# Intra-chunk attention scores and causal masking in the HGRN mixer: one matmul and one masked copy per block

A Trainium2 kernel in Tile, reviewed for correctness before it was run.

## The reference

~~~python
import jax, jax.numpy as jnp
from jax import lax
import numpy as np
D_MODEL = 2048
BATCH = 1
SEQ = 512
DEPTH = 1
CHUNK = 64
Q_BLOCK = 128
D_MIX = D_MODEL
HGRN_WIDTH = D_MIX // 2
HGRN_DK = 128
HGRN_HEADS = HGRN_WIDTH // HGRN_DK
HGRN_DV = HGRN_WIDTH // HGRN_HEADS
FOX_WIDTH = D_MIX - HGRN_WIDTH
FOX_HEAD_DIM = 128
FOX_HEADS = FOX_WIDTH // FOX_HEAD_DIM
D_FF = ((8 * D_MODEL // 3 + 255) // 256) * 256
CONV_WIDTH = 3
EPS = 1e-6
FOX_GATE_BIAS_OFFSET = 2.0
IN_SIZES = (HGRN_HEADS * HGRN_DK, HGRN_HEADS * HGRN_DK, HGRN_WIDTH, HGRN_WIDTH,
            FOX_WIDTH, FOX_WIDTH, FOX_WIDTH, FOX_HEADS)
D_IN = sum(IN_SIZES)
kernel_name = "hymba_hgrn2_fox_convffn_block"
def rmsnorm(x, gain):
    x32 = x.astype(jnp.float32)
    y = x32 * lax.rsqrt(jnp.mean(x32 * x32, axis=-1, keepdims=True) + EPS) * gain.astype(jnp.float32)
    return y.astype(x.dtype)
def gla_chunkwise(q, k, v, logf):
    B, H, L, DK = q.shape
    DV = v.shape[-1]
    N = L // CHUNK
    r = lambda t: t.reshape(B, H, N, CHUNK, t.shape[-1])
    q, k, v, logf = r(q), r(k), r(v), r(logf)
    b = jnp.cumsum(logf, axis=-2)
    b_last = b[..., -1:, :]
    q_dec = q * jnp.exp(b)
    k_dec = k * jnp.exp(-b)
    k_end = k * jnp.exp(b_last - b)
    mask = jnp.tril(jnp.ones((CHUNK, CHUNK), dtype=bool))
    attn = jnp.einsum('bhnck,bhnsk->bhncs', q_dec, k_dec)
    attn = jnp.where(mask, attn, 0.0)
    o_intra = jnp.einsum('bhncs,bhnsv->bhncv', attn, v)
    chunk_decay = jnp.exp(b_last[..., 0, :])
    def step(S, xs):
        qd, ke, vv, dc = xs
        o = jnp.einsum('bhck,bhkv->bhcv', qd, S)
        S = dc[..., None] * S + jnp.einsum('bhck,bhcv->bhkv', ke, vv)
        return S, o
    xs = (jnp.moveaxis(q_dec, 2, 0), jnp.moveaxis(k_end, 2, 0),
          jnp.moveaxis(v, 2, 0), jnp.moveaxis(chunk_decay, 2, 0))
    S0 = jnp.zeros((B, H, DK, DV), jnp.float32)
    _, o_inter = lax.scan(step, S0, xs)
    o = o_intra + jnp.moveaxis(o_inter, 0, 2)
    return o.reshape(B, H, L, DV)
def hgrn2_mixer(q, f_logit, inp, g, lb, norm_gain):
    B, L, _ = q.shape
    dt = q.dtype
    heads = lambda t, d: t.reshape(B, L, HGRN_HEADS, d).transpose(0, 2, 1, 3).astype(jnp.float32)
    qh = heads(q, HGRN_DK) * (HGRN_DK ** -0.5)
    zh = heads(f_logit, HGRN_DK)
    vh = heads(inp, HGRN_DV)
    lbh = lb.astype(jnp.float32).reshape(HGRN_HEADS, HGRN_DK)[None, :, None, :]
    f = lbh + (1.0 - lbh) * jax.nn.sigmoid(zh)
    kh = 1.0 - f
    o = gla_chunkwise(qh, kh, vh, jnp.log(f))
    o = o * lax.rsqrt(jnp.mean(o * o, axis=-1, keepdims=True) + EPS) * norm_gain.astype(jnp.float32)
    o = o * jax.nn.silu(heads(g, HGRN_DV))
    return o.transpose(0, 2, 1, 3).reshape(B, L, HGRN_WIDTH).astype(dt)
def fox_mixer(q, k, v, f_logit, gate_bias):
    B, L, _ = q.shape
    dt = q.dtype
    heads = lambda t: t.reshape(B, L, FOX_HEADS, FOX_HEAD_DIM).transpose(0, 2, 1, 3)
    qh, kh, vh = heads(q), heads(k), heads(v)
    logf = jax.nn.log_sigmoid(f_logit.astype(jnp.float32) + gate_bias.astype(jnp.float32))
    c = jnp.cumsum(logf, axis=1).transpose(0, 2, 1)
    scale = FOX_HEAD_DIM ** -0.5
    kpos = jnp.arange(L)
    def one_block(blk):
        start = blk * Q_BLOCK
        qb = lax.dynamic_slice_in_dim(qh, start, Q_BLOCK, axis=2)
        cb = lax.dynamic_slice_in_dim(c, start, Q_BLOCK, axis=2)
        s = jnp.einsum('bhqd,bhkd->bhqk', qb, kh).astype(jnp.float32) * scale
        s = s + cb[..., :, None] - c[..., None, :]
        qpos = start + jnp.arange(Q_BLOCK)
        s = jnp.where(kpos[None, :] <= qpos[:, None], s, -jnp.inf)
        p = jax.nn.softmax(s, axis=-1)
        return jnp.einsum('bhqk,bhkd->bhqd', p.astype(vh.dtype), vh)
    out = lax.map(one_block, jnp.arange(L // Q_BLOCK))
    out = out.transpose(1, 0, 3, 2, 4).reshape(B, L, FOX_WIDTH)
    return out.astype(dt)
def conv_ffn(h, w_gate, w_up, conv_w, conv_b, w_down):
    L = h.shape[1]
    a = h @ w_gate
    a_pad = jnp.pad(a, ((0, 0), (CONV_WIDTH - 1, 0), (0, 0)))
    a = sum(conv_w[j] * a_pad[:, j:j + L] for j in range(CONV_WIDTH)) + conv_b
    return (jax.nn.silu(a) * (h @ w_up)) @ w_down
def setup_inputs(seed: int = 0) -> dict:
    key = jax.random.key(seed)
    ks = jax.random.split(key, 16)
    nrm = lambda k, shape, s: jax.random.normal(k, shape, jnp.float32) * s
    return {
        'x': nrm(ks[0], (BATCH, SEQ, D_MODEL), 1.0),
        'norm1_gain': 1.0 + nrm(ks[1], (DEPTH, D_MODEL), 0.02),
        'w_in': nrm(ks[2], (DEPTH, D_MODEL, D_IN), D_MODEL ** -0.5),
        'hgrn_lb_param': nrm(ks[3], (DEPTH + 1, HGRN_HEADS * HGRN_DK), 0.5),
        'hgrn_norm_gain': 1.0 + nrm(ks[4], (DEPTH, HGRN_DV), 0.02),
        'fox_gate_bias': FOX_GATE_BIAS_OFFSET + nrm(ks[5], (DEPTH, FOX_HEADS), 0.1),
        'w_out': nrm(ks[6], (DEPTH, D_MIX, D_MODEL), D_MIX ** -0.5),
        'norm2_gain': 1.0 + nrm(ks[7], (DEPTH, D_MODEL), 0.02),
        'w_ffn_gate': nrm(ks[8], (DEPTH, D_MODEL, D_FF), D_MODEL ** -0.5),
        'w_ffn_up': nrm(ks[9], (DEPTH, D_MODEL, D_FF), D_MODEL ** -0.5),
        'ffn_conv_w': nrm(ks[10], (DEPTH, CONV_WIDTH, D_FF), CONV_WIDTH ** -0.5),
        'ffn_conv_b': nrm(ks[11], (DEPTH, D_FF), 0.02),
        'w_ffn_down': nrm(ks[12], (DEPTH, D_FF, D_MODEL), D_FF ** -0.5),
        'final_norm_gain': 1.0 + nrm(ks[13], (D_MODEL,), 0.02),
    }
def reference(x, norm1_gain, w_in, hgrn_lb_param, hgrn_norm_gain, fox_gate_bias, w_out,
              norm2_gain, w_ffn_gate, w_ffn_up, ffn_conv_w, ffn_conv_b, w_ffn_down,
              final_norm_gain):
    split_points = [int(v) for v in np.cumsum(IN_SIZES)[:-1]]
    lb_all = jnp.cumsum(jax.nn.softmax(hgrn_lb_param.astype(jnp.float32), axis=0), axis=0)
    for l in range(DEPTH):
        h = rmsnorm(x, norm1_gain[l])
        proj = h @ w_in[l]
        q_a, f_a, i_a, g_a, q_b, k_b, v_b, f_b = jnp.split(proj, split_points, axis=-1)
        o_a = hgrn2_mixer(q_a, f_a, i_a, g_a, lb_all[l], hgrn_norm_gain[l])
        o_b = fox_mixer(q_b, k_b, v_b, f_b, fox_gate_bias[l])
        x = x + jnp.concatenate([o_a, o_b], axis=-1) @ w_out[l]
        h = rmsnorm(x, norm2_gain[l])
        x = x + conv_ffn(h, w_ffn_gate[l], w_ffn_up[l], ffn_conv_w[l], ffn_conv_b[l], w_ffn_down[l])
    return rmsnorm(x, final_norm_gain)
_drawn_inputs = setup_inputs
def setup_inputs(seed=0):
    import zlib
    import numpy as np
    out = dict(_drawn_inputs(seed))
    spreads = {}
    factors = {'norm1_gain': 2.73,
     'hgrn_norm_gain': 6.597,
     'fox_gate_bias': 3.868,
     'norm2_gain': 4.107,
     'ffn_conv_b': 6.111,
     'final_norm_gain': 2.776}
    for name, (base, spread) in spreads.items():
        noise = np.random.default_rng([zlib.crc32(name.encode()), seed]).standard_normal(out[name].shape)
        drawn = base * np.exp(spread * noise) if base else spread * noise
        out[name] = __import__('jax').numpy.asarray(drawn.astype(out[name].dtype))
    for name, factor in factors.items():
        out[name] = (out[name] * factor).astype(out[name].dtype)
    return out
~~~

## The kernel before

This version passed the check below.

~~~python
from contextlib import ExitStack, nullcontext
import concourse.bass as bass
import concourse.tile as tile
from concourse import mybir
from concourse._compat import with_exitstack
from concourse.masks import make_identity
F32 = mybir.dt.float32
F32R = mybir.dt.float32r
I32 = mybir.dt.int32
AF = mybir.ActivationFunctionType
ALU = mybir.AluOpType
AX = mybir.AxisListType
P = 128
T = 512
D = 2048
KT = D // P
NH = 8
FF = 5632
NF = FF // P
GF = 11
NG = NF // GF
EPS = 1e-6
SCALE = 128.0**-0.5
NEG = -1.0e30
RAW = 1024
LASTK = (11, 12, 4, 5, 6, 3, 7, 0, 1, 8, 2, 9, 10, 13, 14, 15)
PIECE = 512
NLATE = 4
ND = KT - NLATE
WOPEN = 4
FBW = 40
AHEAD = 2
WARM = 10
NPIECE_A = 72 * KT * P // PIECE
NPIECE_D = NF * KT * P // PIECE
QH = T // 2
KP = KT // 2
FORM = KP * P
LEAD = 2
SHIFT = 16
EVEN = 376
EVEN_CM = 24
EVEN_SM = 40
C_G1, C_G2, C_G3 = 0, 16, 32
C_LB = 48
C_HG = 64
C_CW = 65
C_CB = C_CW + 3 * NF
C_FB = C_CB + NF
N_C = C_FB + 1
@with_exitstack
def tile_hymba_block(ctx: ExitStack, tc: tile.TileContext, xT, wst, wgu, wdn, wfb, consts, out, out_t):
    nc = tc.nc
    v, s, pe, gp = nc.vector, nc.scalar, nc.tensor, nc.gpsimd
    pools = {}
    def opened(name, bufs, side="left", **kw):
        cm = tc.tile_pool(name=name, bufs=bufs, side=side, reuse_waits="tile", **kw)
        pools[name] = (cm, cm.__enter__())
        return pools[name][1]
    def closed(*names):
        for name in names:
            pools.pop(name)[0].__exit__(None, None, None)
    def shifted(n):
        opened("sh", 1).tile([P, n], F32, name="shift")
    cp = opened("cp", 1)
    sm = opened("sm", 2)
    ev = opened("ev", 1)
    ev.tile([P, EVEN_SM], F32, name="even_sm")
    mm = opened("mm", 4, space=bass.MemoryType.PSUM)
    mx = opened("mx", 4, space=bass.MemoryType.PSUM)
    pa = opened("pa", 32)
    wr = opened("wr", 2)
    wp = opened("wp", 4)
    even = opened("even", 1, "right")
    even.tile([P, EVEN], F32, name="even")
    cm = opened("cm", 1, "right")
    cm.tile([P, EVEN_CM], F32, name="even_cm")
    po = opened("po", 34, "right")
    px = opened("px", 16, "right")
    def A(dt=F32):
        return pa.tile([P, T], dt, name="at", tag="a")
    def O(dt=F32, shape=(P, T)):
        return po.tile(list(shape), dt, name="ot", tag="o")
    def X():
        return px.tile([P, T], F32, name="xt", tag="x")
    def MM():
        return mm.tile([P, T], F32, name="mmt", tag="mm")
    def MX():
        return mx.tile([P, T], F32, name="mxt", tag="mx")
    def f32(ap):
        return ap.bitcast(F32)
    con = cp.tile([P, N_C], F32, name="con")
    s.dma_start(out=con, in_=consts)
    ones = cp.tile([P, P], F32, name="ones")
    gp.memset(ones, 1.0)
    lead = sm.tile([P, 1], F32, name="lead")
    s.activation(lead, ones[:, 0:1], AF.Copy)
    warm = MX()
    for _ in range(WARM):
        pe.matmul(warm[:, 0:P], lhsT=ones, rhs=ones, start=True, stop=True)
    ident = cp.tile([P, P], F32, name="ident")
    make_identity(nc, ident)
    onesd = cm.tile([P, P], F32R, name="onesd")
    gp.memset(f32(onesd), 1.0 / P)
    epst = cp.tile([P, 1], F32, name="epst")
    gp.memset(epst, EPS)
    causal = cm.tile([P, P], F32, name="causal")
    gp.memset(causal, 1.0)
    gp.affine_select(out=causal, in_=causal, compare_op=ALU.is_ge, fill=0.0, base=0,
                     pattern=[[1, P]], channel_multiplier=-1)
    cmask = cm.tile([P, P], F32, name="cmask")
    gp.memset(cmask, 0.0)
    gp.affine_select(out=cmask, in_=cmask, compare_op=ALU.is_ge, fill=NEG, base=0,
                     pattern=[[-1, P]], channel_multiplier=1)
    class Stream:
        def __init__(self, src, npiece, wr, wp):
            self.src, self.npiece, self.wr, self.wp = src, npiece, wr, wp
            self.n = 0
            self.made = 0
            self.parts = {}
            self.pool = None
        def make(self):
            piece = self.made
            self.made += 1
            r, roff = divmod(piece * PIECE, RAW)
            if roff == 0:
                self.raw = self.wr.tile([P, RAW], F32, name="raw", tag="raw")
                width = PIECE if r == 0 else RAW
                for c in range(0, RAW, width):
                    nc.sync.dma_start(out=self.raw[:, c:c + width], in_=self.src[r, :, c:c + width])
            if self.pool is None:
                hi = self.wp.tile([P, PIECE], F32R, name="whi", tag="whi")
                lo = self.wp.tile([P, PIECE], F32R, name="wlo", tag="wlo")
            else:
                hi, lo = self.pool(F32R), self.pool(F32R)
            src = self.raw[:, roff:roff + PIECE]
            queue_ends[:] = [s.activation(hi, src, AF.Copy),
                             v.tensor_tensor(lo, src, f32(hi), op=ALU.subtract)]
            self.parts[piece] = (hi, lo)
        def piece(self, ahead):
            piece, off = divmod(self.n * P, PIECE)
            while self.made <= min(piece + ahead, self.npiece - 1):
                self.make()
            self.parts = {p: x for p, x in self.parts.items() if p >= piece}
            return *self.parts[piece], off
        def block(self, ahead=AHEAD):
            hi, lo, off = self.piece(ahead)
            self.n += 1
            return hi[:, off:off + P], lo[:, off:off + P]
        def four(self, ahead=AHEAD):
            hi, lo, _ = self.piece(ahead)
            self.n += 4
            return hi, lo
    queue_ends = []
    ws = Stream(wst, NPIECE_A, wr, wp)
    side = []
    def run(e):
        while e[1] <= 0:
            n = next(e[0], None)
            if n is None:
                side.remove(e)
                break
            e[1] = n
    def start(gen):
        side.append([gen, 0])
        run(side[-1])
    def step():
        for e in list(side):
            e[1] -= 1
            run(e)
    def finish():
        while side:
            step()
    last_mm = []
    def mms(ps, blocks, hs, first=True, last=True, ts=slice(0, T)):
        n = len(blocks)
        for i, (k, a, b) in enumerate(blocks):
            xh, xl = hs[k]
            pe.matmul(ps, lhsT=a, rhs=xh[:, ts], start=(first and i == 0), stop=False)
            pe.matmul(ps, lhsT=a, rhs=xl[:, ts], start=False, stop=False)
            last_mm[:] = [pe.matmul(ps, lhsT=b, rhs=xh[:, ts], start=False, stop=(last and i == n - 1))]
    def unit(ps, ks, hs, first=True, last=True):
        for i, k in enumerate(ks):
            mms(ps, [(k, *ws.block())], hs, first and i == 0, last and i == len(ks) - 1)
            step()
    def split(src, new, scale=None):
        hi, lo = new(F32R), new(F32R)
        if scale is None:
            s.activation(hi, src, AF.Copy)
            v.tensor_tensor(lo, src, f32(hi), op=ALU.subtract)
        else:
            s.activation(hi, src, AF.Copy, scale=scale)
            v.scalar_tensor_tensor(lo, src, scale, f32(hi), op0=ALU.mult, op1=ALU.subtract)
        return hi, lo
    def square_acc(acc, src, first, eng=v):
        if first:
            s.activation(acc, src, AF.Square)
        else:
            sq = sm.tile([P, T], F32, name="sq", tag="sq")
            sq = sq[:, 0:src.shape[1]]
            s.activation(sq, src, AF.Square)
            eng.tensor_tensor(acc, acc, sq, op=ALU.add)
    def rms_stats(accs, put, gap, behind=False):
        n = accs[0].shape[1]
        m = n // P
        yield gap
        st = MX()
        with tc.issue_after(last_mm[0].ins) if behind else nullcontext():
            for i in range(m):
                for j, acc in enumerate(accs):
                    pe.matmul(st[:, i:i + 1], lhsT=acc[:, i * P:(i + 1) * P], rhs=ones[:, 0:1],
                              start=(j == 0), stop=(j == len(accs) - 1))
        va = sm.tile([P, 4], F32, name="va")[:, 0:m]
        v.tensor_scalar(va, st[:, 0:m], 1.0 / D, EPS, op0=ALU.mult, op1=ALU.add)
        sd = sm.tile([P, 4], F32, name="sd")[:, 0:m]
        s.activation(sd, va, AF.Sqrt)
        r0 = sm.tile([P, 4], F32, name="r0")[:, 0:m]
        v.reciprocal(r0, sd)
        u = sm.tile([P, 4], F32, name="u")[:, 0:m]
        for i in range(m):
            r = r0[:, i:i + 1]
            v.tensor_scalar(u[:, i:i + 1], r, r, va[:, i:i + 1], op0=ALU.mult, op1=ALU.mult)
        v.tensor_scalar(u, u, -0.5, 1.5, op0=ALU.mult, op1=ALU.add)
        dg = sm.tile([P, T], F32, name="dg", tag="sq")[:, 0:n]
        for i in range(m):
            v.tensor_scalar(dg[:, i * P:(i + 1) * P], ident, u[:, i:i + 1], r0[:, i:i + 1],
                            op0=ALU.mult, op1=ALU.mult)
        yield min(gap, 8)
        bc = MX()
        pe.matmul(bc[:, 0:n], lhsT=ones, rhs=dg, start=True, stop=True)
        put(u, r0, bc[:, 0:n])
    hs = []
    acc1 = O()
    def load_x(k):
        xk = X()
        nc.sync.dma_start(out=xk, in_=xT[k * P:(k + 1) * P, :])
        hs.append(split(xk, A, con[:, C_G1 + k:C_G1 + k + 1]))
        return xk
    def v_unit(first=False):
        pss = [MM() for _ in range(4)]
        for k in range(KT):
            if first:
                before(k)
            hi, lo = ws.four(0 if first and k < 8 else AHEAD)
            xh, xl = hs[k]
            for i in range(4):
                ts = slice(i * P, (i + 1) * P)
                pe.matmul(pss[i], lhsT=xh[:, ts], rhs=hi, start=(k == 0), stop=False)
                pe.matmul(pss[i], lhsT=xl[:, ts], rhs=hi, start=False, stop=False)
                pe.matmul(pss[i], lhsT=xh[:, ts], rhs=lo, start=False, stop=(k == KT - 1))
                step()
            if first:
                after(k)
        return pss
    def v_out(pss):
        vt = []
        for i in range(4):
            t = X()
            if i % 2 == 0:
                s.activation(t, pss[i], AF.Copy, scale=rt1[:, i:i + 1])
            else:
                v.tensor_scalar_mul(t, pss[i], rt1[:, i:i + 1])
            vt.append(t)
        return vt
    def v_out_split(pss):
        vt = []
        for i in range(3):
            hi = px.tile([P, T], F32R, name="xt", tag="x")
            s.activation(hi, pss[i], AF.Copy, scale=rt1[:, i:i + 1])
            lo = px.tile([P, T], F32R, name="xt", tag="x")
            v.scalar_tensor_tensor(lo, pss[i], rt1[:, i:i + 1], f32(hi), op0=ALU.mult, op1=ALU.subtract)
            vt.append((hi, lo))
        t = X()
        v.tensor_scalar_mul(t, pss[3], rt1[:, 3:4])
        vt.append(t)
        return vt
    rt1 = cp.tile([P, 4], F32, name="rt1")
    R = cp.tile([P, T], F32, name="R", tag="R")
    def put1(u, r0, bc):
        v.tensor_tensor(rt1, u, r0, op=ALU.mult)
        s.activation(R, bc, AF.Copy)
    def before(k):
        for j in range(max(2 * k - 1, 0), min(2 * k + 1, KT)):
            xs.append(load_x(j))
        if k == 12:
            start(rms_stats([acc1], put1, 7))
    def after(k):
        js = range(16 * (k - 5) // 7, 16 * (k - 4) // 7) if 5 <= k < 12 else []
        if js:
            with tc.issue_after(queue_ends[0].ins), tc.issue_after(queue_ends[1].ins):
                for j in js:
                    square_acc(acc1, xs[j], j == 0)
    xs = []
    vts = v_out(v_unit(True))
    lbp = con[:, C_LB:C_LB + 16].rearrange("p (r h) -> p r h", r=2)
    lmx = cp.tile([P, NH], F32, name="lmx")
    v.tensor_tensor(lmx, lbp[:, 0, :], lbp[:, 1, :], op=ALU.max)
    le = cp.tile([P, 2, NH], F32, name="le")
    for r in range(2):
        v.tensor_tensor(le[:, r, :], lbp[:, r, :], lmx, op=ALU.subtract)
    s.activation(le, le, AF.Exp)
    v.tensor_tensor(lmx, le[:, 0, :], le[:, 1, :], op=ALU.add)
    v.reciprocal(lmx, lmx)
    lb = cp.tile([P, NH], F32, name="lb")
    v.tensor_tensor(lb, le[:, 0, :], lmx, op=ALU.mult)
    lc = cp.tile([P, NH], F32, name="lc")
    v.tensor_tensor(lc, le[:, 1, :], lmx, op=ALU.mult)
    nlc = cp.tile([P, NH], F32, name="nlc")
    v.tensor_scalar_mul(nlc, lc, -1.0)
    fst = O()
    gp.memset(fst, 0.0)
    scl = {}
    for nm in ("qm", "qi", "km", "ke"):
        scl[nm] = [cm.tile([P, 4, 2], F32, name=f"s{nm}{b}") for b in range(2)]
        for b in range(2):
            gp.memset(scl[nm][b], 1.0)
    oo = {}
    def until(st, name):
        while name not in st:
            yield 1
    def project(st, name):
        ps = MM()
        unit(ps, range(KT), hs)
        st[name] = ps
    def hgrn_mix(h, vt, st):
        hd = h % 4
        vs = slice(hd * P, (hd + 1) * P)
        yield from until(st, "z")
        z = O()
        v.tensor_tensor(z, st["z"], R, op=ALU.mult)
        s.activation(z, z, AF.Sigmoid)
        f = O()
        v.tensor_scalar(f, z, lc[:, h:h + 1], lb[:, h:h + 1], op0=ALU.mult, op1=ALU.add)
        v.tensor_scalar(z, z, nlc[:, h:h + 1], lc[:, h:h + 1], op0=ALU.mult, op1=ALU.add)
        fv = f.rearrange("p (c t) -> p c t", t=64)
        fs = fst.rearrange("p (c t) -> p c t", t=64)
        v.tensor_copy(fs[:, :, 0:1], fv[:, :, 0:1])
        v.memset(fv[:, :, 0:1], 0.0)
        e = O()
        v.tensor_tensor_scan(e, f, fst, 0.0, op0=ALU.mult, op1=ALU.add)
        ei = O()
        for b in range(2):
            v.reciprocal(ei[:, b * 256:(b + 1) * 256], e[:, b * 256:(b + 1) * 256])
        ev = e.rearrange("p (c b t) -> p c b t", b=2, t=64)
        eiv = ei.rearrange("p (c b t) -> p c b t", b=2, t=64)
        sq, si, sk, se = (scl[n][h % 2] for n in ("qm", "qi", "km", "ke"))
        v.tensor_copy(sq[:, :, 0:1], eiv[:, :, 0, 63:64])
        v.tensor_copy(si[:, :, 1:2], ev[:, :, 0, 63:64])
        v.tensor_copy(sk[:, :, 0:1], ev[:, :, 0, 63:64])
        v.tensor_tensor(se[:, :, 0:1], ev[:, :, 0, 63:64], ev[:, :, 1, 63:64], op=ALU.mult)
        v.tensor_copy(se[:, :, 1:2], ev[:, :, 1, 63:64])
        v.tensor_tensor(z, z, ei, op=ALU.mult)
        def scaled(src, sc):
            t = O()
            v.tensor_tensor(t.rearrange("p (c b t) -> p c b t", b=2, t=64),
                            src.rearrange("p (c b t) -> p c b t", b=2, t=64),
                            sc.unsqueeze(3).broadcast_to([P, 4, 2, 64]), op=ALU.mult)
            return t
        ke = scaled(z, se)
        km = scaled(z, sk)
        yield from until(st, "q")
        q = O()
        v.scalar_tensor_tensor(q, st["q"], SCALE, R, op0=ALU.mult, op1=ALU.mult)
        v.tensor_tensor(q, q, e, op=ALU.mult)
        qm = scaled(q, sq)
        qi = scaled(q, si)
        at = O()
        gp.memset(at, 0.0)
        yield 3
        pt = MX()
        for c in range(3):
            pe.transpose(pt[:, c * P:(c + 1) * P], ke[:, c * P:(c + 1) * P], ident)
        ket = O()
        s.activation(ket[:, 0:3 * P], pt[:, 0:3 * P], AF.Copy)
        yield 5
        pat = MX()
        for c in range(4):
            c0 = c * P
            pe.matmul(pat[:, c0 + 64:c0 + P], lhsT=km[:, c0:c0 + P], rhs=qm[:, c0 + 64:c0 + P],
                      start=True, stop=True)
            pe.matmul(pat[0:64, c0:c0 + 64], lhsT=km[:, c0:c0 + 64], rhs=qm[:, c0:c0 + 64], start=True, stop=True)
        av = at.rearrange("p (c t) -> p c t", t=P)
        pv = pat.rearrange("p (c t) -> p c t", t=P)
        ci = causal.bitcast(I32)
        for n, ts in ((P, slice(64, P)), (64, slice(0, 64))):
            v.copy_predicated(av[0:n, :, ts], ci[0:n, ts].unsqueeze(1).broadcast_to([n, 4, 64]), pv[0:n, :, ts])
        psu = MX()
        for c in range(3):
            pe.matmul(psu[:, c * P:(c + 1) * P], lhsT=ket[:, c * P:(c + 1) * P], rhs=vt[c][:, vs],
                      start=True, stop=True)
        S = O()
        s.activation(S[:, 0:P], psu[:, 0:P], AF.Copy)
        for c in range(1, 3):
            v.scalar_tensor_tensor(S[:, c * P:(c + 1) * P], S[:, (c - 1) * P:c * P], se[:, c, 0:1],
                                   psu[:, c * P:(c + 1) * P], op0=ALU.mult, op1=ALU.add)
        yield 6
        pout = MX()
        for c in range(4):
            cs = slice(c * P, (c + 1) * P)
            pe.matmul(pout[:, cs], lhsT=vt[c][:, vs], rhs=at[:, cs], start=True, stop=(c == 0))
            if c:
                pe.matmul(pout[:, cs], lhsT=S[:, (c - 1) * P:c * P], rhs=qi[:, cs], start=False, stop=True)
        osq = O()
        s.activation(osq, pout, AF.Square)
        parts = split(osq, O)
        yield 6
        pms = MX()
        for i, part in enumerate(parts):
            pe.matmul(pms, lhsT=onesd, rhs=part, start=(i == 0), stop=(i == 1))
        rs = O()
        s.activation(rs, pms, AF.Sqrt, bias=epst)
        for b in range(2):
            v.reciprocal(rs[:, b * 256:(b + 1) * 256], rs[:, b * 256:(b + 1) * 256])
        o = O()
        v.scalar_tensor_tensor(o, pout, con[:, C_HG:C_HG + 1], rs, op0=ALU.mult, op1=ALU.mult)
        yield from until(st, "gate")
        v.tensor_tensor(o, o, st["gate"], op=ALU.mult)
        oo[h] = o
    def hgrn_gate(st):
        yield from until(st, "g")
        g = O()
        v.tensor_tensor(g, st["g"], R, op=ALU.mult)
        sg = O()
        s.activation(sg, g, AF.Sigmoid)
        v.tensor_tensor(g, g, sg, op=ALU.mult)
        st["gate"] = g
    def hgrn(h, vt):
        st = {}
        start(hgrn_gate(st))
        start(hgrn_mix(h, vt, st))
        for name in "zqg":
            project(st, name)
    sel = cm.tile([FBW, NH], F32R, name="sel")
    cq = cm.tile([P, 4, NH], F32, name="cq")
    wfs, c2 = [], []
    def gate_weights():
        gp.memset(f32(sel), 0.0)
        s.activation(sel[0:NH], ident[0:NH, 0:NH], AF.Copy)
        s.activation(sel[32:FBW], ident[32:FBW, 32:FBW], AF.Copy)
        for i in range(2):
            raw = sm.tile([P, 8, NH], F32, name="wf")
            gp.dma_start(out=raw, in_=wfb[:, 8 * i:8 * i + 8])
            wf = O(F32R, (P, 8, FBW))
            gp.memset(f32(wf), 0.0)
            s.activation(wf[:, :, 0:NH], raw, AF.Copy)
            v.tensor_tensor(wf[:, :, 32:FBW], raw, f32(wf[:, :, 0:NH]), op=ALU.subtract)
            wfs.append(wf)
    def O8():
        return O(F32, (NH, T))
    def gates_mix(pf):
        lx = O8()
        s.activation(lx, pf[32:FBW], AF.Copy)
        v.tensor_tensor(lx, lx, pf[0:NH], op=ALU.add)
        yield 1
        v.tensor_tensor(lx, lx, R[0:NH], op=ALU.mult)
        yield 1
        v.tensor_scalar(lx, lx, con[0:NH, C_FB:C_FB + 1], None, op0=ALU.add)
        yield 1
        ex = O8()
        v.scalar_tensor_tensor(ex, lx, -1.0, lx, op0=ALU.mult, op1=ALU.max)
        yield 1
        s.activation(ex, ex, AF.Exp, scale=-1.0)
        v.tensor_scalar(lx, lx, 0.0, None, op0=ALU.min)
        yield 1
        dn = O8()
        v.tensor_scalar(dn, ex, 2.0, None, op0=ALU.add)
        yield 1
        v.reciprocal(dn, dn)
        yield 1
        v.tensor_tensor(ex, ex, dn, op=ALU.mult)
        yield 1
        s2 = O8()
        v.tensor_tensor(s2, ex, ex, op=ALU.mult)
        yield 1
        v.tensor_scalar_mul(dn, s2, 1.0 / 17)
        yield 1
        for n in (15, 13, 11, 9, 7, 5, 3):
            v.scalar_tensor_tensor(dn, dn, 1.0 / n, s2, op0=ALU.add, op1=ALU.mult)
            yield 1
        v.scalar_tensor_tensor(dn, dn, 1.0, ex, op0=ALU.add, op1=ALU.mult)
        yield 1
        v.scalar_tensor_tensor(lx, dn, -2.0, lx, op0=ALU.mult, op1=ALU.add)
        yield 1
        v.memset(dn, 1.0)
        yield 1
        cc = O8()
        v.tensor_tensor_scan(cc, dn, lx, 0.0, op0=ALU.mult, op1=ALU.add)
        yield 1
        yield 12
        pcq = MX()
        for i in range(4):
            pe.transpose(pcq[:, i * NH:(i + 1) * NH], cc[:, i * P:(i + 1) * P], ident[0:NH, 0:NH])
        c = O(F32R, (FBW, T))
        gp.memset(f32(c), 0.0)
        s.activation(c[0:NH], cc, AF.Copy)
        v.tensor_tensor(c[32:FBW], cc, f32(c[0:NH]), op=ALU.subtract)
        s.activation(cq, pcq[:, 0:4 * NH].rearrange("p (i h) -> p i h", h=NH), AF.Copy)
        c2.append(c)
    def gates():
        pf = MM()
        for k in range(KT):
            for i in range(2):
                pe.matmul(pf[0:FBW], lhsT=wfs[k // 8][:, k % 8], rhs=hs[k][i],
                          start=(k == 0 and i == 0), stop=(k == KT - 1 and i == 1))
        start(gates_mix(pf))
    for h in range(4):
        hgrn(h, vts)
    vts = v_out(v_unit())
    for h in range(4, 8):
        if h == 6:
            gate_weights()
        hgrn(h, vts)
    gates()
    def fox_mix(h, vt, st):
        hd = h % 4
        vs = slice(hd * P, (hd + 1) * P)
        yield from until(st, "k")
        kk = O()
        v.tensor_tensor(kk, st["k"], R, op=ALU.mult)
        kh, kl = split(kk, O)
        yield 4
        pcb = MX()
        pe.matmul(pcb, lhsT=sel[:, h:h + 1].broadcast_to([FBW, P]), rhs=c2[0], start=True, stop=True)
        cb = O()
        s.activation(cb, pcb, AF.Copy)
        yield from until(st, "q")
        q = O()
        v.scalar_tensor_tensor(q, st["q"], SCALE, R, op0=ALU.mult, op1=ALU.mult)
        qh, ql = split(q, O)
        pts = [(O(F32R), O(F32R)) for _ in range(3)]
        last = sm.tile([P, P], F32, name="last")
        def scores(i):
            n = (i + 1) * P
            sp = MX()
            if i == 0:
                pe.matmul(sp[:, 0:n], lhsT=q[:, 0:n], rhs=kk[:, 0:n], start=True, stop=True)
            else:
                mms(sp[:, 0:n], [(0, qh[:, i * P:n], ql[:, i * P:n])], [(kh, kl)], ts=slice(0, n))
            t = O()
            v.scalar_tensor_tensor(t[:, 0:n], sp[:, 0:n], cq[:, i, h:h + 1], cb[:, 0:n],
                                   op0=ALU.add, op1=ALU.subtract)
            v.tensor_tensor(t[:, i * P:n], t[:, i * P:n], cmask, op=ALU.add)
            nm = sm.tile([P, 1], F32, name="nm")
            v.reduce_max(nm, t[:, 0:n], axis=AX.X, negate=True)
            rs = sm.tile([P, 1], F32, name="rs")
            s.activation(t[:, 0:n], t[:, 0:n], AF.Exp, bias=nm, accum_out=rs)
            v.reciprocal(rs, rs)
            v.tensor_scalar_mul(t[:, 0:n], t[:, 0:n], rs)
            return t
        def turn(i, t):
            n = (i + 1) * P
            pp = MX()
            for j in range(i + 1):
                pe.transpose(pp[:, j * P:(j + 1) * P], t[:, j * P:(j + 1) * P], ident)
            for j in range(i + 1):
                src = pp[:, j * P:(j + 1) * P]
                if j == 3:
                    s.activation(last, src, AF.Copy)
                else:
                    cs = slice(i * P, n)
                    s.activation(pts[j][0][:, cs], src, AF.Copy)
                    v.tensor_tensor(pts[j][1][:, cs], src, f32(pts[j][0][:, cs]), op=ALU.subtract)
        yield 6
        ts = []
        for i in range(4):
            ts.append(scores(i))
            yield 3
            if i >= 1:
                turn(i - 1, ts[i - 1])
        yield 7
        turn(3, ts[3])
        yield 5
        pout = MX()
        for j in range(3):
            hi, lo = vt[j]
            mms(pout[:, j * P:T], [(0, hi[:, vs], lo[:, vs])], [pts[j]], first=(j == 0), last=False,
                ts=slice(j * P, T))
        pe.matmul(pout[:, 3 * P:T], lhsT=vt[3][:, vs], rhs=last, start=False, stop=True)
        o = O()
        s.activation(o, pout, AF.Copy)
        oo[NH + h] = o
    def fox(h, vt):
        st = {}
        start(fox_mix(h, vt, st))
        for name in "kq":
            project(st, name)
    for half in range(2):
        vts = v_out_split(v_unit())
        for h in range(4 * half, 4 * half + 4):
            fox(h, vts)
    dr = opened("dr", 1, space=bass.MemoryType.DRAM)
    x1d = dr.tile([KT, P, T], F32, name="x1d")
    actd = dr.tile([NF, 2, P, T], F32, name="actd")
    os_ = {}
    pss = [MM() for _ in range(WOPEN)]
    for ps in pss:
        for k in range(KT - 1):
            if k not in os_:
                os_[k] = split(oo[k], A)
            unit(ps, [k], os_, first=(k == 0), last=False)
    finish()
    os_[KT - 1] = split(oo[KT - 1], A)
    closed("px", "po", "cm")
    tt = opened("tt", 1, "right")
    xr = opened("xr", 1, "right")
    NAMES = ("b11", "n1", "b21", "n2", "b22", "n4", "t3")
    forms = {n: [] for n in NAMES}
    acc2 = tt.tile([P, T], F32, name="acc2")
    def form_tiles(pool, name, j):
        return [pool.tile([P, QH], F32R, name=f"{name}{c}{j}") for c in "hl"]
    early = {(n, j): form_tiles(tt, n, j) for n in NAMES[::-1] for j in range(KP - 1)[::-1]}
    def form(name, j, src):
        hi, lo = early[name, j] if j < KP - 1 else form_tiles(tl, name, j)
        s.activation(hi, src, AF.Copy)
        v.tensor_tensor(lo, src, f32(hi), op=ALU.subtract)
        forms[name].append((hi, lo))
    def temp():
        return xr.tile([P, QH], F32, name="tq", tag="tq", bufs=2)
    def first_forms(j, ha):
        b11, b12 = ha[:, 0:QH], ha[:, QH:T]
        form("b11", j, b11)
        n1 = temp()
        v.tensor_tensor(n1, b11, b12, op=ALU.subtract)
        form("n1", j, n1)
        return n1
    def other_forms(j, ha, hb, n1):
        b12, b21, b22 = ha[:, QH:T], hb[:, 0:QH], hb[:, QH:T]
        form("b21", j, b21)
        n2 = temp()
        v.scalar_tensor_tensor(n2, n1, -1.0, b22, op0=ALU.mult, op1=ALU.subtract)
        form("n2", j, n2)
        form("b22", j, b22)
        v.tensor_tensor(n2, n2, b21, op=ALU.add)
        form("n4", j, n2)
        t3 = temp()
        v.tensor_tensor(t3, b22, b12, op=ALU.subtract)
        form("t3", j, t3)
    hg = []
    def x1_out(d, ps):
        t = xr.tile([P, T], F32, name="xr", tag="xr")
        gp.dma_start(out=t, in_=xT[d * P:(d + 1) * P, :])
        v.tensor_tensor(t, t, ps, op=ALU.add)
        nc.sync.dma_start(out=x1d[d], in_=t)
        square_acc(acc2, t, d == 0)
        g = xr.tile([P, T], F32, name="hg", tag="hg", bufs=2)
        s.activation(g, t, AF.Copy, scale=con[:, C_G2 + d:C_G2 + d + 1])
        hg.append(g)
        if d == KT - 2:
            return
        if d == KT - 1:
            other_forms(KP - 1, hg[-2], hg[-1], n1_last)
        elif d % 2:
            other_forms(d // 2, hg[d - 1], hg[d], first_forms(d // 2, hg[d - 1]))
    for d, ps in enumerate(pss):
        unit(ps, [KT - 1], os_, first=False)
        x1_out(d, ps)
    for d in range(WOPEN, KT):
        ps = MM()
        unit(ps, range(KT) if d < KT - 1 else LASTK, os_)
        if d < KT - 1:
            x1_out(d, ps)
    closed("wp", "wr", "pa")
    tl = opened("tl", 1)
    n1_last = first_forms(KP - 1, hg[-1])
    R2 = cp.tile([P, T], F32, name="R2", tag="R")
    nR2 = tl.tile([P, T], F32, name="nR2")
    def put2(u, r0, bc):
        s.activation(R2, bc, AF.Copy)
        s.activation(nR2, bc, AF.Copy, scale=-1.0)
    wf = opened("wf", 8)
    shifted(SHIFT)
    wh = opened("wh", LEAD + 2)
    ORDER = ("a11", "s1", "a12", "s2", "s4", "a22", "s3")
    raw = {}
    def W():
        return wf.tile([P, FORM], F32, name="wq", tag="wq")
    def load(f, name, q, q2=None):
        if (f, name) not in raw:
            raw[f, name] = W()
        t = raw[f, name]
        nc.sync.dma_start(out=t, in_=wgu[f, q])
        if q2 is not None:
            gp.dma_start(out=t, in_=wgu[f, q2], accum_op=ALU.add)
    def loads(f):
        if f == 0:
            raw[f, "s3"] = W()
            load(f, "a11", 2)
            load(f, "s1", 0)
            load(f, "a22", 1)
            load(f, "a12", 3)
            load(f, "s3", 0, 2)
        else:
            load(f, "a11", 2)
            load(f, "s1", 0, 1)
            load(f, "a12", 3)
            load(f, "a22", 1)
            load(f, "s3", 0, 2)
    def add(f, name, into, y):
        t = raw[f, name] = raw.pop((f, into))
        v.tensor_tensor(t, t, raw[f, y], op=ALU.add)
    ready = {}
    def prepare(g):
        f, i = divmod(g, 7)
        if f >= NF or g in ready:
            return
        if i == 0 and f + 1 < NF:
            loads(f + 1)
        name = ORDER[i]
        if (f, name) == (0, "s1"):
            v.tensor_tensor(raw[f, name], raw[f, name], raw[f, "a22"], op=ALU.add)
        t = raw[f, name]
        hi = wh.tile([P, FORM], F32R, name="fhi", tag="fhi")
        lo = wh.tile([P, FORM], F32R, name="flo", tag="flo")
        s.activation(hi, t, AF.Copy)
        v.tensor_tensor(lo, t, f32(hi), op=ALU.subtract)
        ready[g] = (hi, lo)
        if name == "s1":
            add(f, "s2", "a11", "s1")
        if name == "s2":
            add(f, "s4", "s2", "a12")
    def product(g, ps, first=True):
        prepare(g + LEAD)
        hi, lo = ready.pop(g)
        rhs = forms[NAMES[g % 7]]
        for j in range(KP):
            a, b = hi[:, j * P:(j + 1) * P], lo[:, j * P:(j + 1) * P]
            th, tl = rhs[j]
            kw = {"skip_group_check": not first}
            pe.matmul(ps, lhsT=a, rhs=th, start=(first and j == 0), stop=False, **kw)
            pe.matmul(ps, lhsT=a, rhs=tl, start=False, stop=False, **kw)
            last_mm[:] = [pe.matmul(ps, lhsT=b, rhs=th, start=False, stop=(j == KP - 1), **kw)]
            step()
    def half(pool):
        return pool.tile([P, QH], F32, name="pq", tag="mm" if pool is mm else "mx")
    def G(name, shape=(P, T), dt=F32):
        return gt.tile(list(shape), dt, name=name, tag=name)
    def glu(f):
        cw = con[:, C_CW + 3 * f:C_CW + 3 * f + 3]
        g = 7 * f
        L, H = slice(0, QH), slice(QH, T)
        x, y, z, w = half(mm), half(mx), half(mm), half(mx)
        p1, p5, u2, u3 = (G(n, (P, QH)) for n in ("p1", "p5", "u2", "u3"))
        a, uu = G("a"), G("uu")
        product(g, x)
        s.activation(p1, x, AF.Copy)
        product(g + 1, z)
        s.activation(p5, z, AF.Copy)
        product(g + 2, x, first=False)
        s.activation(a[:, L], x, AF.Copy)
        product(g + 3, y)
        v.tensor_tensor(u2, p1, y, op=ALU.add)
        product(g + 4, z, first=False)
        v.tensor_tensor(a[:, H], u2, z, op=ALU.add)
        product(g + 5, w)
        product(g + 6, y, first=False)
        v.tensor_tensor(u3, p1, y, op=ALU.add)
        v.tensor_tensor(uu[:, H], u3, p5, op=ALU.add)
        v.tensor_tensor(uu[:, L], u3, w, op=ALU.subtract)
        v.tensor_tensor(a, a, R2, op=ALU.mult)
        t = G("t")
        s.activation(t, a, AF.Identity, scale=cw[:, 2:3], bias=con[:, C_CB + f:C_CB + f + 1])
        v.scalar_tensor_tensor(t[:, 1:T], a[:, 0:T - 1], cw[:, 1:2], t[:, 1:T], op0=ALU.mult, op1=ALU.add)
        v.scalar_tensor_tensor(t[:, 2:T], a[:, 0:T - 2], cw[:, 0:1], t[:, 2:T], op0=ALU.mult, op1=ALU.add)
        v.tensor_tensor(uu, uu, nR2, op=ALU.mult)
        s.activation(t, t, AF.Silu)
        v.tensor_tensor(uu, uu, t, op=ALU.mult)
        hi, lo = G("ah", dt=F32R), G("al", dt=F32R)
        s.activation(hi, uu, AF.Copy)
        v.tensor_tensor(lo, uu, f32(hi), op=ALU.subtract)
        for i, part in enumerate((hi, lo)):
            nc.sync.dma_start(out=actd[f, i], in_=f32(part))
    loads(0)
    for g in range(LEAD):
        prepare(g)
    x1_out(KT - 1, ps)
    closed("xr")
    gt = opened("gt", 1)
    start(rms_stats([acc2], put2, 4 * KP, behind=True))
    for f in range(NF):
        glu(f)
    closed("gt", "wh", "sh", "wf", "tl", "tt")
    yp = opened("yp", 8)
    wr = opened("wr", 3)
    wp = opened("wp", 4)
    pq = opened("pq", 50, "right")
    py = opened("py", 22, "right")
    ws = Stream(wdn, NPIECE_D, wr, wp)
    def Q(dt=F32):
        return pq.tile([P, T], dt, name="qt", tag="q")
    def O():
        return py.tile([P, T], F32, name="ot", tag="o")
    def A():
        return yp.tile([P, T], F32, name="yt", tag="y")
    X = O
    def acts_of(f):
        parts = (Q(F32R), Q(F32R))
        for i, part in enumerate(parts):
            gp.dma_start(out=f32(part), in_=actd[f, i])
        return parts
    acts = [acts_of(f) for f in range(GF)]
    x1 = []
    for d in range(KT):
        t = X()
        gp.dma_start(out=t, in_=x1d[d])
        x1.append(t)
    for g in range(NG - 1):
        nxt = []
        for d in range(KT):
            ps = MX()
            unit(ps, range(GF), acts)
            v.tensor_tensor(x1[d], x1[d], ps, op=ALU.add)
            if d < GF:
                nxt.append(acts_of((g + 1) * GF + d))
        acts = nxt
    x1t, g3 = [], O()
    def turn_late():
        dg = sm.tile([P, T], F32, name="dg", tag="sq")
        for j in range(NLATE):
            v.tensor_scalar_mul(dg[:, j * P:(j + 1) * P], ident, con[:, C_G3 + ND + j:C_G3 + ND + j + 1])
        for i in range(4):
            pt = MX()
            for j in range(NLATE):
                pe.transpose(pt[:, j * P:(j + 1) * P], x1[ND + j][:, i * P:(i + 1) * P], ident)
            t = O()
            s.activation(t, pt, AF.Copy)
            x1t.append(t)
            yield 3
        pg = MX()
        pe.matmul(pg, lhsT=ones, rhs=dg, start=True, stop=True)
        s.activation(g3, pg, AF.Copy)
    start(turn_late())
    acc3 = O()
    for d in range(ND):
        ps = MX()
        unit(ps, range(GF), acts)
        v.tensor_tensor(x1[d], x1[d], ps, op=ALU.add)
        square_acc(acc3, x1[d], d == 0)
        if d == ND - 2:
            ws.pool = Q
    late = [ws.four() for _ in range(GF)]
    part = sm.tile([P, 4], F32, name="part")
    def sums3():
        yield 5
        st = MX()
        for i in range(4):
            pe.matmul(st[:, i:i + 1], lhsT=acc3[:, i * P:(i + 1) * P], rhs=ones[:, 0:1], start=True, stop=True)
        v.tensor_scalar(part, st[:, 0:4], 1.0 / D, EPS, op0=ALU.mult, op1=ALU.add)
    def gained(i):
        ys = {}
        for d in range(0, ND, 4):
            ys[d] = A().rearrange("p (j t) -> p j t", j=4)
            for j in range(4):
                s.activation(ys[d][:, j], x1[d + j][:, i * P:(i + 1) * P], AF.Copy,
                             scale=con[:, C_G3 + d + j:C_G3 + d + j + 1])
        return ys
    def norm(i, ps, ys, gap):
        ts = slice(i * P, (i + 1) * P)
        z = x1t[i]
        v.tensor_tensor(z, z, ps, op=ALU.add)
        sq = A()
        va, sd, r, u = (sm.tile([P, 1], F32, name=n, tag=n) for n in ("va", "sd", "r0", "u"))
        s.activation(sq, z, AF.Square, accum_out=va)
        v.tensor_scalar(va, va, 1.0 / D, part[:, i:i + 1], op0=ALU.mult, op1=ALU.add)
        s.activation(sd, va, AF.Sqrt)
        v.reciprocal(r, sd)
        v.tensor_scalar(u, r, r, va, op0=ALU.mult, op1=ALU.mult)
        v.tensor_scalar(u, u, -0.5, 1.5, op0=ALU.mult, op1=ALU.add)
        dg = sm.tile([P, P], F32, name="dg", tag="sq")
        v.tensor_scalar(dg, ident, u, r, op0=ALU.mult, op1=ALU.mult)
        v.tensor_tensor(u, u, r, op=ALU.mult)
        v.scalar_tensor_tensor(z, z, u, g3, op0=ALU.mult, op1=ALU.mult)
        nc.sync.dma_start(out=out_t[ts, :], in_=z)
        if gap:
            yield gap
        bc = MX()[:, 0:P]
        pe.matmul(bc, lhsT=ones, rhs=dg, start=True, stop=True)
        for d, y in ys.items():
            v.tensor_tensor(y, y, bc.unsqueeze(1).broadcast_to([P, 4, P]), op=ALU.mult)
            nc.sync.dma_start(out=out[d * P:(d + 4) * P, ts].rearrange("(j p) t -> p j t", p=P), in_=y)
    start(sums3())
    for i in range(4):
        ys = gained(i)
        ps = MX()
        for k, (hi, lo) in enumerate(late):
            xh, xl = (x[:, i * P:(i + 1) * P] for x in acts[k])
            pe.matmul(ps, lhsT=xh, rhs=hi, start=(k == 0), stop=False)
            pe.matmul(ps, lhsT=xl, rhs=hi, start=False, stop=False)
            pe.matmul(ps, lhsT=xh, rhs=lo, start=False, stop=(k == GF - 1))
            step()
        start(norm(i, ps, ys, 6 if i < 3 else 0))
    finish()
    closed("py", "pq", "wp", "wr", "yp", "even", "dr", "mx", "mm", "ev", "sm", "cp")
def _weights(w_in, w_out, w_gate, w_up, w_down):
    import numpy as np
    def cols(w, c0, n):
        return w[:, c0:c0 + n].reshape(-1, P, n).transpose(1, 0, 2).reshape(P, -1)
    W = 1024
    parts = []
    for half in range(2):
        parts.append(cols(w_in, 2 * W + half * 512, 512))
        for h in range(4 * half, 4 * half + 4):
            parts += [cols(w_in, c * W + h * P, P) for c in (1, 0, 3)]
    for half in range(2):
        parts.append(cols(w_in, 6 * W + half * 512, 512))
        for h in range(4 * half, 4 * half + 4):
            parts += [cols(w_in, c * W + h * P, P) for c in (5, 4)]
    last = D - P
    parts += [cols(w_out[:last], d * P, P) for d in range(WOPEN)]
    parts += [cols(w_out[last:], d * P, P) for d in range(WOPEN)]
    parts += [cols(w_out, d * P, P) for d in range(WOPEN, KT - 1)]
    order = np.concatenate([np.arange(k * P, (k + 1) * P) for k in LASTK])
    parts.append(cols(w_out[order], last, P))
    head, parts = parts, []
    for g in range(NG):
        rows = w_down[g * GF * P:(g + 1) * GF * P]
        nd = KT if g + 1 < NG else ND
        parts += [cols(rows, d * P, P) for d in range(nd)]
        parts += [cols(rows, nd * P, D - nd * P)] if nd < KT else []
    def rows_of(parts):
        n = sum(p.shape[1] for p in parts) // RAW
        flat = np.concatenate(parts, axis=1)
        return np.ascontiguousarray(flat.reshape(P, n, RAW).transpose(1, 0, 2))
    wgu = np.stack([w.reshape(KP, 2, P, NF, P).transpose(3, 1, 2, 0, 4) for w in (w_up, w_gate)], axis=1)
    return rows_of(head), np.ascontiguousarray(wgu.reshape(NF, 4, P, FORM)), rows_of(parts)
def kernel(**inputs):
    import numpy as np
    import concourse.bacc as bacc
    from concourse.bass_utils import run_bass_kernel_spmd
    a = {k: np.asarray(x) for k, x in inputs.items()}
    w_in = a["w_in"][0]
    wst, wgu, wdn = _weights(w_in, a["w_out"][0], a["w_ffn_gate"][0], a["w_ffn_up"][0], a["w_ffn_down"][0])
    arrays = {
        "xT": np.ascontiguousarray(a["x"][0].T),
        "wst": wst, "wgu": wgu, "wdn": wdn,
        "wfb": np.ascontiguousarray(w_in[:, 7168:7176].reshape(KT, P, NH).transpose(1, 0, 2)),
    }
    con = np.zeros((P, N_C), np.float32)
    con[:, C_G1:C_G1 + 16] = a["norm1_gain"][0].reshape(KT, P).T
    con[:, C_G2:C_G2 + 16] = a["norm2_gain"][0].reshape(KT, P).T
    con[:, C_G3:C_G3 + 16] = a["final_norm_gain"].reshape(KT, P).T
    con[:, C_LB:C_LB + 16] = a["hgrn_lb_param"].reshape(2, NH, P).transpose(2, 0, 1).reshape(P, 16)
    con[:, C_HG] = a["hgrn_norm_gain"][0]
    con[:, C_CW:C_CW + 3 * NF] = a["ffn_conv_w"][0].reshape(3, NF, P).transpose(2, 1, 0).reshape(P, 3 * NF)
    con[:, C_CB:C_CB + NF] = a["ffn_conv_b"][0].reshape(NF, P).T
    con[0:NH, C_FB] = a["fox_gate_bias"][0]
    arrays["consts"] = con
    nc = bacc.Bacc("TRN2", target_bir_lowering=False, num_devices=1)
    aps = [nc.dram_tensor(n, arrays[n].shape, F32, kind="ExternalInput").ap() for n in ("xT", "wst", "wgu", "wdn", "wfb", "consts")]
    y = nc.dram_tensor("yT", (ND * P, T), F32, kind="ExternalOutput").ap()
    yt = nc.dram_tensor("y", (T, NLATE * P), F32, kind="ExternalOutput").ap()
    with tile.TileContext(nc) as tc:
        tile_hymba_block(tc, *aps, y, yt)
    r = run_bass_kernel_spmd(nc, [arrays], core_ids=[0])
    return np.concatenate([r.results[0]["yT"].T, r.results[0]["y"]], axis=1)[None]
~~~

## The change

The HGRN mixer scores each 128-token chunk from `km` and `qm`, which are referenced to the middle of the chunk, and keeps the causal part in the zeroed tile `at`. The change computes each chunk's full 128x128 score block with one matmul in place of a 128x64 and a 64x64 matmul. It then applies the whole causal triangle with one `copy_predicated` over all four chunks. This removes four matmuls and one Vector instruction per head and makes the code simpler.

~~~diff
--- before.py
+++ after.py
@@ -375,16 +375,13 @@
         yield 5
         pat = MX()
         for c in range(4):
             c0 = c * P
-            pe.matmul(pat[:, c0 + 64:c0 + P], lhsT=km[:, c0:c0 + P], rhs=qm[:, c0 + 64:c0 + P],
-                      start=True, stop=True)
-            pe.matmul(pat[0:64, c0:c0 + 64], lhsT=km[:, c0:c0 + 64], rhs=qm[:, c0:c0 + 64], start=True, stop=True)
+            pe.matmul(pat[:, c0:c0 + P], lhsT=km[:, c0:c0 + P], rhs=qm[:, c0:c0 + P], start=True, stop=True)
         av = at.rearrange("p (c t) -> p c t", t=P)
         pv = pat.rearrange("p (c t) -> p c t", t=P)
         ci = causal.bitcast(I32)
-        for n, ts in ((P, slice(64, P)), (64, slice(0, 64))):
-            v.copy_predicated(av[0:n, :, ts], ci[0:n, ts].unsqueeze(1).broadcast_to([n, 4, 64]), pv[0:n, :, ts])
+        v.copy_predicated(av, ci.unsqueeze(1).broadcast_to([P, 4, P]), pv)
         psu = MX()
         for c in range(3):
             pe.matmul(psu[:, c * P:(c + 1) * P], lhsT=ket[:, c * P:(c + 1) * P], rhs=vt[c][:, vs],
                       start=True, stop=True)
~~~

## The check

The check is the build for the chip, then a run in the instruction-level simulator with its race detector on. The run must end, and the outputs must be finite and agree with the reference within bounds. The ways it can end:

A. it passes
B. a data race: two accesses to the same memory (SBUF, PSUM or DRAM) that nothing orders, a PSUM bank conflict among them
C. a semaphore race: a wait that different increments can meet, or an increment or clear that is not ordered with a wait and can change what the wait sees
D. deadlock or hang: instructions wait on each other for ever, whether the build finds the cycle, the simulator stops, or the run times out
E. NaN or inf turns up in an output or on the way
F. wrong values: finite, but they differ from the reference by more than the check allows
G. a read of memory that was never written or still holds another tile's data, or an access out of bounds
H. the build refuses the kernel: no space, an operand or instruction that the hardware rules do not allow, or a check of the builder such as low-precision accumulation
I. the chip stops the program with an error

## The review, before the run

**What the new instructions touch.** `pat` is one PSUM bank, [128, 512] fp32. Four matmuls write disjoint 128-column ranges, each with `start=True, stop=True`. Nothing accumulates across them, so clearing the bank's written-bits at each start loses no data. The old code left `pat[64:128, c0:c0+64]` unwritten and never read it. The new code writes all of `pat` before the copy reads it, so there is no uninitialised read.

**Ordering.** `gp.memset(at, 0.0)`, the matmuls, the copy and the later `rhs=at[:, cs]` all go through pool tiles, so Tile orders them. The change adds no tile, slot or yield. Slot counts and side-work pacing are as before.

**Mask and shapes.** `causal` keeps 1.0 where t - s >= 0, over the full 128x128. `ci.unsqueeze(1).broadcast_to([P, 4, P])` matches `av` and `pv`, both [P, 4, P]. `scaled` already broadcasts over a contiguous destination in the same way. The copy has one PSUM data input; the mask and output are in SBUF. The selected entries equal the earlier ones, so a pure select leaves `at` unchanged.

**Numerics of the added quadrant (least trust).** The only new arithmetic is keys s in the second half against queries t in the first half.
- For a first-half query, `sq` holds `eiv[:, :, 0, 63:64]`, so qm = q·e0(t)/e0(63).
- For a second-half key, `sk` stays 1, so km = k/e1(s).
- The product is q·k·e0(t)/(e0(63)·e1(s)). At t=0, s=63 it is the inverse of almost 127 tokens of decay.

The three quadrants computed before never exceed one 64-token inverse decay.

Size of that decay:
- `norm1_gain` is scaled by 2.73, so the gate logits have a standard deviation near 2.73.
- lb = sigmoid(p0 - p1), and the difference has standard deviation 0.707. Over 1024 channels the smallest lb is about 0.09, and several channels lie below 0.15.
- With lb = 0.092, f = lb + (1-lb)·sigmoid(2.73n) gives a mean log f of about -0.86 and a standard deviation of about 0.78.
- Over 64 tokens that is -55 ± 6. The inverse, at most about e^75, fits in fp32, so the old quadrants, `ei`, `km` and `qm` stay finite.
- Over 127 tokens it is -109 ± 9. fp32 ends at e^88.7. Allowing for q ≈ 0.24 and k up to 0.9, overflow needs a decay of only about e^-91.

Channels with lb near 0.11 average about -101, and four chunks per channel give many tries. Overflow in the corner of this quadrant is close to certain. Products of opposite sign from different channels can also give inf - inf = NaN within the sum over 128 channels.

**Does it matter?** Every overflowing entry lies strictly above the causal diagonal. `copy_predicated` should not select it, and `at` keeps its zero. If nothing inspects intermediates, the output is finite and right. If the simulator refuses non-finite results of an instruction, the first such `pat` matmul or the copy that reads it stops the run.

The old split is evidence on this point. It streams the same 64+64 columns and copies the same 256+256 elements per partition, so it saves no streaming work. Its only effect is never to form this quadrant. The fox mask also uses a finite `NEG = -1.0e30` in place of -inf.

**Other faults.** Wrong values would need the mask to multiply rather than select. A build refusal would need `copy_predicated` to reject the [P, 4, P] form, although the earlier [n, 4, 64] form was accepted. No semaphore, DMA or DRAM access changes.

Chances: A 0.25, B 0.01, C 0.005, D 0.005, E 0.67, F 0.02, G 0.015, H 0.02, I 0.005.

Forecast: E.

## The result

The version produced NaN or inf.

~~~text
NonfiniteError: mxt_848 has 878 nonfinite elements, 1.3397216796875%
~~~

## Why

**The lines.** The fault is in the single matmul per chunk:

`pe.matmul(pat[:, c0:c0 + P], lhsT=km[:, c0:c0 + P], rhs=qm[:, c0:c0 + P], start=True, stop=True)`

It also forms the quadrant of second-half keys (partitions 64 to 127) against first-half queries (the first 64 columns of each chunk). The earlier pair of matmuls never wrote that quadrant.

**The arithmetic.** Write e0 and e1 for the decays accumulated in the two 64-token halves.
- `v.tensor_copy(sq[:, :, 0:1], eiv[:, :, 0, 63:64])` makes a first-half query q·e0(t)/e0(63).
- `sk` stays 1 for the second half, so a second-half key is k/e1(s).
- Their product is q·k·e0(t)/(e0(63)·e1(s)), the inverse of up to 127 tokens of decay.
- The other quadrants hold at most about one half's inverse decay.

With the scaled `norm1_gain`, the review puts the strongest channels near -0.86 in log per token. That gives about e^55 over 64 tokens and e^109 over 127, against an fp32 end at e^88.7. Every column of `km` and `qm` was already an operand in the version that passed, so the new excess arises in products and sums of finite operands.

**The message.** 878 is 1.3397216796875% of 65,536, which is 128 × 512, one whole `mxt` tile. The new quadrants hold 4 × 64 × 64 = 16,384 elements, so 878 is 5.4% of them. At about 106 tokens to overflow, a triangular corner of about 6% of a quadrant would be hit, so the size fits.

The count also speaks against a later tile. Nonfinite entries passed into `at` would spoil whole columns of `pout`, and `pms` has the same value on all partitions. Both would give multiples of 128, and 878 is not one. `psu` does not depend on `pat`. The tile is therefore very probably a `pat`.

The whole-tile percentage fits the read of `pv` by `v.copy_predicated(av, ci.unsqueeze(1).broadcast_to([P, 4, P]), pv)`, which covers all 65,536 elements.

**The repair.** No repair is shown. The smallest supported one restores the two matmuls and the two-step copy, which is the version before; that version passed. It is a cure, because the overflowing quadrant is never computed.

The two parts, each restored alone:
- Restoring only the matmuls would leave the full copy reading a quadrant of `pat` that this tile never wrote (not run).
- Restoring only the copies would leave the overflow in PSUM, perhaps unread (not run).

The `causal` mask and the zeroing of `at` have nothing to do with the fault. Every entry of the new quadrant lies off the causal part.

**Not settled.** The message does not name the instruction, the head, the positions, or whether the values are inf or NaN. It does not show whether the output would have been right had the run gone on.

## On a chip

The overflow itself should also form on a chip, since the Trainium skill's page "TensorE: Matmul & The Clock Gate" gives fp32 accumulation into PSUM. If `copy_predicated` purely selects, the masked entries never reach `at` and only the checker objects; if it computes with unselected elements, the output would be spoilt. Nothing shown settles which.

## The review in hindsight

The review was right. The deciding step was to take the one quadrant that the old code skipped and write out its exponent: "The product is q·k·e0(t)/(e0(63)·e1(s))". It then put numbers on it from the input scales, e^109 against "fp32 ends at e^88.7".

It also did not stop at the observation that the mask discards those entries. It named both places where a check on intermediates could stop the run, "the first such `pat` matmul or the copy that reads it". The whole-tile percentage in the message fits the copy.

It read the old split as evidence, noting that the split cost no extra streaming and only avoided this quadrant. The remaining 0.25 for a pass rested on whether intermediates are inspected. The code could not tell that, but ending E of the check reads "NaN or inf turns up in an output or on the way", which counts intermediates, so the doubt was larger than the printed text supports.

## What to carry to other kernels

When a change computes a full block and masks afterwards where only part was computed before, work out the range of the newly computed part, even if the mask throws it away. With factored decays such as q·e and k/e, count how many tokens of inverse decay each quadrant can collect, and compare the log with 88.7 for fp32 using the real input scales. A nonfinite intermediate can fail the check before any mask discards it.
